# A change to a kernel

A Trainium2 kernel in raw Bass for eight cores. Each change is traced through the code before it is run; then its result is given, and at the end why.

## The reference

~~~python
import math
import jax, jax.numpy as jnp
from jax import lax
import numpy as np
D_MODEL = 1024
BATCH = 16
SEQ = 2048
DEPTH = 2
CHUNK = 64
N_MIXERS = 2
N_A = (DEPTH + 1) // 2
N_B = DEPTH // 2
CONV_W = 3
CONV_GROUPS = 16
HG_EXPAND = 128
HG_HEADS = D_MODEL // HG_EXPAND
HG_DV = D_MODEL // HG_HEADS
MEM_LEN = 256
X_HEADS = 4
X_HEAD_DIM = D_MODEL // X_HEADS
D_FF = ((8 * D_MODEL // 3 + 255) // 256) * 256
EPS = 1e-6
kernel_name = "hybrid_shortconv_hgrn2_memxattn"
def rmsnorm(x, g):
    xf = x.astype(jnp.float32)
    y = xf * lax.rsqrt(jnp.mean(xf * xf, axis=-1, keepdims=True) + EPS)
    return (y * g.astype(jnp.float32)).astype(x.dtype)
def short_conv_mixer(h, w_in, w_conv, w_out):
    s = h.shape[1]
    gb, gc, u = jnp.split(h @ w_in, 3, axis=-1)
    u = gc * u
    up = jnp.pad(u, ((0, 0), (CONV_W - 1, 0), (0, 0)))
    z = sum(w_conv[j] * up[:, j:j + s] for j in range(CONV_W))
    return (gb * z) @ w_out
def _gla_chunk_step(state, inp):
    q, k, v, logg = inp
    c = q.shape[2]
    b = jnp.cumsum(logg, axis=2)
    o_inter = jnp.einsum('bhtk,bhkv->bhtv', q * jnp.exp(b), state)
    tri = jnp.tril(jnp.ones((c, c), dtype=bool))
    dec = jnp.where(tri[None, None, :, :, None],
                    b[:, :, :, None, :] - b[:, :, None, :, :], -jnp.inf)
    attn = jnp.einsum('bhtk,bhsk,bhtsk->bhts', q, k, jnp.exp(dec))
    o_intra = jnp.einsum('bhts,bhsv->bhtv', attn, v)
    b_last = b[:, :, -1:, :]
    new_state = (jnp.exp(b_last[:, :, 0, :])[..., None] * state
                 + jnp.einsum('bhsk,bhsv->bhkv', k * jnp.exp(b_last - b), v))
    return new_state, o_inter + o_intra
def hgrn2_mixer(h, w_in, w_out, g_norm, lb):
    bsz, s, _ = h.shape
    q, f, i, og = jnp.split(h @ w_in, 4, axis=-1)
    q = jax.nn.silu(q.astype(jnp.float32))
    lbf = lb.astype(jnp.float32)
    g = lbf + (1.0 - lbf) * jax.nn.sigmoid(f.astype(jnp.float32))
    k = 1.0 - g
    logg = jnp.log(g)
    nc = s // CHUNK
    def to_chunks(t, d):
        return t.astype(jnp.float32).reshape(bsz, nc, CHUNK, HG_HEADS, d).transpose(1, 0, 3, 2, 4)
    xs = (to_chunks(q, HG_EXPAND), to_chunks(k, HG_EXPAND), to_chunks(i, HG_DV), to_chunks(logg, HG_EXPAND))
    s0 = jnp.zeros((bsz, HG_HEADS, HG_EXPAND, HG_DV), jnp.float32)
    _, o = lax.scan(_gla_chunk_step, s0, xs)
    o = o.transpose(1, 0, 3, 2, 4).reshape(bsz, s, HG_HEADS, HG_DV)
    o = rmsnorm(o, g_norm.reshape(HG_HEADS, HG_DV))
    o = o.reshape(bsz, s, D_MODEL).astype(h.dtype) * jax.nn.silu(og)
    return o @ w_out
def memory_cross_attn(h, mem_n, w_q, w_kv, w_o):
    bsz, s, _ = h.shape
    q = (h @ w_q).reshape(bsz, s, X_HEADS, X_HEAD_DIM)
    k, v = jnp.split(mem_n @ w_kv, 2, axis=-1)
    k = k.reshape(bsz, -1, X_HEADS, X_HEAD_DIM)
    v = v.reshape(bsz, -1, X_HEADS, X_HEAD_DIM)
    sc = jnp.einsum('bshd,bmhd->bhsm', q.astype(jnp.float32), k.astype(jnp.float32)) * (X_HEAD_DIM ** -0.5)
    p = jax.nn.softmax(sc, axis=-1).astype(h.dtype)
    o = jnp.einsum('bhsm,bmhd->bshd', p, v).reshape(bsz, s, D_MODEL)
    return o @ w_o
def swiglu(h, w_in, w_out):
    a, b = jnp.split(h @ w_in, 2, axis=-1)
    return (jax.nn.silu(a) * b) @ w_out
def setup_inputs(seed: int = 0) -> dict:
    key = jax.random.key(seed)
    ks = jax.random.split(key, 24)
    d = D_MODEL
    def w(k, shape, fan_in):
        return jax.random.normal(k, shape, jnp.float32) * fan_in ** -0.5
    def gain(k, shape):
        return 1.0 + 0.02 * jax.random.normal(k, shape, jnp.float32)
    return {
        "x": jax.random.normal(ks[0], (BATCH, SEQ, d), jnp.float32),
        "mem": jax.random.normal(ks[1], (BATCH, MEM_LEN, d), jnp.float32),
        "norm_mix": gain(ks[2], (DEPTH, d)),
        "conv_w_in": w(ks[3], (N_A, d, 3 * d), d),
        "conv_w": w(ks[4], (N_A, CONV_W, d), CONV_W),
        "conv_w_out": w(ks[5], (N_A, d, d), d),
        "hgrn_w_in": w(ks[6], (N_B, d, 4 * d), d),
        "hgrn_w_out": w(ks[7], (N_B, d, d), d),
        "hgrn_norm": gain(ks[8], (N_B, d)),
        "hgrn_lb": 0.5 * jax.random.normal(ks[9], (DEPTH, d), jnp.float32),
        "norm_xattn": gain(ks[10], (DEPTH, d)),
        "norm_mem": gain(ks[11], (DEPTH, d)),
        "xattn_w_q": w(ks[12], (DEPTH, d, d), d),
        "xattn_w_kv": w(ks[13], (DEPTH, d, 2 * d), d),
        "xattn_w_o": w(ks[14], (DEPTH, d, d), d),
        "norm_ffn": gain(ks[15], (DEPTH, d)),
        "ffn_w_in": w(ks[16], (DEPTH, d, 2 * D_FF), d),
        "ffn_w_out": w(ks[17], (DEPTH, D_FF, d), D_FF),
        "final_norm": gain(ks[18], (d,)),
    }
def reference(x, mem, norm_mix, conv_w_in, conv_w, conv_w_out, hgrn_w_in, hgrn_w_out, hgrn_norm, hgrn_lb,
              norm_xattn, norm_mem, xattn_w_q, xattn_w_kv, xattn_w_o, norm_ffn, ffn_w_in, ffn_w_out, final_norm):
    lb_all = jnp.cumsum(jax.nn.softmax(hgrn_lb.astype(jnp.float32), axis=0), axis=0)
    lb_all = lb_all - lb_all[0:1]
    for i in range(DEPTH):
        h = rmsnorm(x, norm_mix[i])
        if i % N_MIXERS == 0:
            j = i // N_MIXERS
            y = short_conv_mixer(h, conv_w_in[j], conv_w[j], conv_w_out[j])
        else:
            j = i // N_MIXERS
            y = hgrn2_mixer(h, hgrn_w_in[j], hgrn_w_out[j], hgrn_norm[j], lb_all[i])
        x = x + y
        h = rmsnorm(x, norm_xattn[i])
        x = x + memory_cross_attn(h, rmsnorm(mem, norm_mem[i]), xattn_w_q[i], xattn_w_kv[i], xattn_w_o[i])
        h = rmsnorm(x, norm_ffn[i])
        x = x + swiglu(h, ffn_w_in[i], ffn_w_out[i])
    return rmsnorm(x, final_norm)
~~~

## The kernel

This version passes the check below. Parts that the changes do not touch are left out, as marked.

~~~python
import numpy as np
from contextlib import ExitStack
import concourse.bass as bass
import concourse.mybir as mybir
from concourse.bass_utils import run_bass_kernel_spmd
F32 = mybir.dt.float32
BF16 = mybir.dt.bfloat16
ALU = mybir.AluOpType
AF = mybir.ActivationFunctionType
D = 1024
DFF = 2816
MEM = 256
EPS = 1e-6
NSLOT = 4
EPOCH = 4096
ENGINES = ("pe", "act", "dve", "pool", "sp")
class Op:
    __slots__ = ("eng", "fn", "reads", "writes", "dma", "idx", "waits", "signal", "count", "semkey")
    def __init__(self, eng, fn, reads, writes, dma):
        self.eng = eng
        self.fn = fn
        self.reads = tuple(reads)
        self.writes = tuple(writes)
        self.dma = dma
        self.waits = {}
        self.signal = False
        self.count = 0
        self.semkey = None
class Prog:
    def __init__(self):
        self.ops = []
    def add(self, eng, fn, reads=(), writes=(), dma=None):
        op = Op(eng, fn, reads, writes, dma)
        op.idx = len(self.ops)
        self.ops.append(op)
        return op
    def pe(self, fn, reads=(), writes=()):
        return self.add("pe", fn, reads, writes)
    def act(self, fn, reads=(), writes=()):
        return self.add("act", fn, reads, writes)
    def dve(self, fn, reads=(), writes=()):
        return self.add("dve", fn, reads, writes)
    def pool(self, fn, reads=(), writes=()):
        return self.add("pool", fn, reads, writes)
    def dma(self, q, stream, fn, reads=(), writes=()):
        return self.add(q, fn, reads, writes, dma=stream)
    def analyze(self, force_signal=()):
# ... lines 48 to 50 left out
        for op in self.ops:
# ... lines 52 to 64 left out
            for d in deps:
                a = self.ops[d]
                if a.dma is not None:
                    nd.append(d)
                    continue
                if op.dma is None and a.eng == op.eng and a.eng == "pe":
                    continue
                if d > best.get(a.eng, -1):
# ... lines 73 to 87 left out
        for op in self.ops:
            if not op.signal:
                continue
            if op.dma is not None:
                key = ("dma", op.dma)
                cnt[key] = cnt.get(key, 0) + 16
                op.count = cnt[key]
            else:
                r = raw.get(op.eng, 0)
                key = ("eng", op.eng, r // EPOCH)
# ... lines 98 to 119 left out
    def emit(self, sems, block, final_waits=()):
        per = {e: [o for o in self.ops if o.eng == e] for e in ENGINES}
        def run(name):
            def body(eng):
                for op in per[name]:
                    for k, v in op.waits.items():
                        eng.wait_ge(sems[k], v)
                    ins = op.fn(eng)
                    if op.signal:
                        ins.then_inc(sems[op.semkey], 16 if op.dma is not None else 1)
                if name == "sp":
                    for k, v in final_waits:
                        eng.wait_ge(sems[k], v)
            return body
# ... lines 134 to 138 left out
FFN_GROUPS = ((0, 8), (8, 8), (16, 6))
def layer_pieces(l):
    out = []
    if l % 2 == 0:
# ... lines 143 to 146 left out
        for p in range(2):
            out.append(("out", ("conv", p, 8), [("conv_w_out", j, 0, 8, p * 512, 512, 0)]))
    else:
        j = l // 2
        for p in range(4):
# ... lines 152 to 175 left out
def all_pieces():
    res = []
    for l in range(2):
        res.append(layer_pieces(l))
    return res
# ... lines 181 to 195 left out
def _fm(v):
    return np.asarray(v, np.float32).reshape(8, 128).T
CST_COLS = {}
def pack_consts(inputs):
    cols = []
    off = [0]
    def put(name, arr):
        CST_COLS[name] = (off[0], arr.shape[1])
        off[0] += arr.shape[1]
        cols.append(arr)
# ... lines 206 to 211 left out
    put("gn", _fm(inputs["hgrn_norm"][0]))
    for jj in range(3):
        put("cw%d" % jj, _fm(inputs["conv_w"][0][jj]))
    for jj in range(2):
        put("lb%d" % jj, _fm(inputs["hgrn_lb"][jj]))
    return np.ascontiguousarray(np.concatenate(cols, axis=1))
def const_tables():
    s = np.arange(128)
    tri = (s[:, None] <= s[None, :]).astype(np.float32)
    ident = np.eye(128, dtype=np.float32)
    return np.ascontiguousarray(np.concatenate([ident, tri], axis=1))
def build_program(S, NSEQ, nsub=6, final=True):
    NT = S // 512
    NL = S // 128
# ... lines 226 to 232 left out
    xd = nc.dram_tensor("xT", [NSEQ, D, S], F32, kind="ExternalInput").ap()
    md = nc.dram_tensor("memT", [NSEQ, D, MEM], F32, kind="ExternalInput").ap()
    wpd = nc.dram_tensor("wp", [npieces, 128, 8 * 512], F32, kind="ExternalInput").ap()
    cstd = nc.dram_tensor("cst", [128, ncst], F32, kind="ExternalInput").ap()
    ctabd = nc.dram_tensor("ctab", [128, 256], F32, kind="ExternalInput").ap()
    od = nc.dram_tensor("outT", [NSEQ, D, S], F32, kind="ExternalOutput").ap()
    P = Prog()
    es = ExitStack()
    sb = lambda name, shape, dt: es.enter_context(nc.sbuf_tensor(name, shape, dt))
    xT = sb("xT_sb", [128, 8, S], F32)
    hT = sb("hT_sb", [128, 8, S], BF16)
    aT = sb("aT_sb", [128, 8, S], BF16)
    slots = [sb("slot%d" % i, [128, 8, 512], BF16) for i in range(NSLOT)]
    NF, NB = 11, 12
    big = sb("F_sb", [128, NF, 512], F32)
# ... lines 248 to 275 left out
    psb = [es.enter_context(nc.psum_tensor("ps%d" % i, [128, 512], F32)) for i in range(8)]
    ps_state = {"n": 0}
    ps_state["ring"] = list(range(8))
    def nps():
        r = ps_state["ring"]
        b = r[ps_state["n"] % len(r)]
        ps_state["n"] += 1
        return b
    def cc(name, c=None):
        o, n = CST_COLS[name]
        if c is None:
            return cst[:, o:o + n]
        return cst[:, o + c:o + c + 1]
    P.dma("sp", "cst0", lambda e: e.dma_start(out=cst[:], in_=cstd), writes=["cst"])
    P.dma("sp", "cst1", lambda e: e.dma_start(out=ctab, in_=ctabd), writes=[("F", 10)])
    P.dve(lambda e: e.tensor_copy(out=identb[:], in_=ctab[:, 0:128]), reads=[("F", 10)], writes=["identb"])
    P.dve(lambda e: e.tensor_copy(out=maskb[:], in_=ctab[:, 128:256]), reads=[("F", 10)], writes=["maskb"])
# ... lines 293 to 303 left out
    def xtok(c, tt):
        return ("x", c, tt)
    def htok(tt):
        return ("h", tt)
    def atok(c, tt):
        return ("a", c, tt)
    def norm_squares(src_fn, N, reads, btmps, cs):
        for c in cs:
            bi = btmps[c % len(btmps)]
            P.act(lambda e, c=c, bi=bi: e.activation(out=Bp[bi][:, 0:N], in_=src_fn(c), func=AF.Square),
                  reads=[reads(c)], writes=[("B", bi)])
    def norm_sums(pb, N, btmps, cs):
        for c in cs:
            bi = btmps[c % len(btmps)]
            P.pe(lambda e, c=c, bi=bi: e.matmul(psb[pb][:, 0:N], lhsT=onesb[:], rhs=Bp[bi][:, 0:N],
                                                start=(c == 0), stop=(c == 7)),
                 reads=[("B", bi), "onesb"], writes=[("ps", pb)])
    def norm_root(N, ftmp, pb):
        P.act(lambda e: e.activation(out=Fp[ftmp][:, 0:N], in_=psb[pb][:, 0:N], func=AF.Ln,
                                     bias=EPS, scale=1.0 / D),
              reads=[("ps", pb)], writes=[("F", ftmp)])
        P.act(lambda e: e.activation(out=Fp[ftmp][:, 0:N], in_=Fp[ftmp][:, 0:N], func=AF.Exp, scale=-0.5),
              reads=[("F", ftmp)], writes=[("F", ftmp)])
    def norm_apply(src_fn, g_name, N, reads, out_fn, out_writes, ftmp, cs):
        for c in cs:
            P.dve(lambda e, c=c: e.scalar_tensor_tensor(out=out_fn(c), in0=src_fn(c), scalar=cc(g_name, c),
                                                        in1=Fp[ftmp][:, 0:N], op0=ALU.mult, op1=ALU.mult),
                  reads=[reads(c), ("F", ftmp), "cst"], writes=[out_writes(c)])
    def norm_scale(src_fn, g_name, N, reads, out_fn, out_writes, ftmp, pb):
        norm_root(N, ftmp, pb)
        norm_apply(src_fn, g_name, N, reads, out_fn, out_writes, ftmp, range(8))
    def norm_tile(src_fn, g_name, N, reads, out_fn, out_writes, ftmp, btmps):
        pb = nps()
        n = len(btmps)
        for c0 in range(0, 8, n):
            cs = range(c0, min(8, c0 + n))
            norm_squares(src_fn, N, reads, btmps, cs)
            norm_sums(pb, N, btmps, cs)
        norm_scale(src_fn, g_name, N, reads, out_fn, out_writes, ftmp, pb)
    pending = []
    def flush():
        while pending:
            pending.pop(0)()
    def norm_late(src_fn, g_name, N, reads, out_fn, out_writes, ftmp, after=None):
        btmps = list(range(8))
        norm_squares(src_fn, N, reads, btmps, range(8))
        def rest():
            pb = nps()
            norm_sums(pb, N, btmps, range(8))
            norm_scale(src_fn, g_name, N, reads, out_fn, out_writes, ftmp, pb)
            if after is not None:
                after()
        pending.append(rest)
    def out_stage(slot, stok, info, after_tile=None):
        _, p, nkc = info
        for tt in range(NT):
            ts = slice(tt * 512, (tt + 1) * 512)
            for mo in range(4):
                pb = nps()
                ca = p * 4 + mo
                for kc in range(nkc):
                    P.pe(lambda e, kc=kc, mo=mo, pb=pb, ts=ts: e.matmul(
                        psb[pb][:], lhsT=slot[:, kc, mo * 128:(mo + 1) * 128], rhs=aT[:, kc, ts],
                        start=(kc == 0), stop=(kc == nkc - 1)),
                        reads=[stok, atok(kc, tt)], writes=[("ps", pb)])
                P.dve(lambda e, ca=ca, pb=pb, ts=ts: e.tensor_tensor(out=xT[:, ca, ts], in0=psb[pb][:],
                                                                     in1=xT[:, ca, ts], op=ALU.add),
                      reads=[("ps", pb), xtok(ca, tt)], writes=[xtok(ca, tt)])
            if after_tile is not None:
                after_tile(tt)
    def norm_args(g_name, tt):
        ts = slice(tt * 512, (tt + 1) * 512)
        return (lambda c: xT[:, c, ts], g_name, 512, lambda c: xtok(c, tt), lambda c: hT[:, c, ts], lambda c: htok(tt))
    def norm_one(g_name, tt, late=None):
        args = norm_args(g_name, tt)
        if late is None:
            norm_tile(*args, ftmp=9 + tt % 2, btmps=list(range(8)))
        else:
            norm_late(*args, ftmp=late)
    def lagged(g_name, late):
        def hook(tt):
            if tt >= 1:
                norm_one(g_name, tt - 1)
            if tt == NT - 1:
                norm_one(g_name, tt, late)
        return hook
    vstate = {"n": 0}
    def conv_in(slot, stok, m, tts):
        for tt in tts:
            ts = slice(tt * 512, (tt + 1) * 512)
# ... lines 394 to 396 left out
            if tt == 0:
                P.pool(lambda e, vb=vb: e.memset(vb[:, 0:2], 0.0), writes=[vtk])
            else:
                P.pool(lambda e, vb=vb: e.tensor_copy(out=vb[:, 0:2], in_=car[:, m, :]), reads=[("car", m)], writes=[vtk])
            pbs = []
            for sec in range(3):
                pb = nps()
                pbs.append(pb)
                for kc in range(8):
                    P.pe(lambda e, kc=kc, sec=sec, pb=pb, ts=ts: e.matmul(
                        psb[pb][:], lhsT=slot[:, kc, sec * 128:(sec + 1) * 128], rhs=hT[:, kc, ts],
                        start=(kc == 0), stop=(kc == 7)),
                        reads=[stok, htok(tt)], writes=[("ps", pb)])
            pgb, pgc, pu = pbs
            fu, fz = 2 + (tt % 2), 4 + (tt % 2)
# ... lines 412 to 419 left out
            P.act(lambda e, vb=vb, fz=fz, m=m: e.activation(out=Fp[fz], in_=vb[:, 2:514], func=AF.Copy,
                                                            scale=cc("cw2", m)),
                  reads=[vtk, "cst"], writes=[("F", fz)])
            P.dve(lambda e, vb=vb, fz=fz, m=m: e.scalar_tensor_tensor(out=Fp[fz], in0=vb[:, 1:513],
# ... lines 424 to 430 left out
            P.dve(lambda e, pgb=pgb, fz=fz, m=m, ts=ts: e.tensor_tensor(out=aT[:, m, ts], in0=psb[pgb][:],
                                                                        in1=Fp[fz], op=ALU.mult),
                  reads=[("ps", pgb), ("F", fz)], writes=[atok(m, tt)])
    def conv_stage(take, free, after):
        held = [take() for _ in range(4)]
        k = 0
        for tts in ((0, 1), (2,), (3,)):
            for m in range(4):
                for tt in tts:
                    conv_in(*held[m], m, (tt,))
                    if k in after:
                        after[k]()
                    k += 1
                if tts == (3,):
                    free()
        for m in range(4, 8):
            conv_in(*take(), m, range(NT))
            free()
    def ffn_in(slot, stok, lc0):
        for tt in range(NT):
            if tt == 1:
                flush()
            ts = slice(tt * 512, (tt + 1) * 512)
            for l2 in range(2):
                pa, pbk = nps(), nps()
                for (pb, co) in ((pa, l2 * 128), (pbk, 256 + l2 * 128)):
                    for kc in range(8):
                        P.pe(lambda e, kc=kc, pb=pb, co=co, ts=ts: e.matmul(
                            psb[pb][:], lhsT=slot[:, kc, co:co + 128], rhs=hT[:, kc, ts],
                            start=(kc == 0), stop=(kc == 7)),
                            reads=[stok, htok(tt)], writes=[("ps", pb)])
                fs = 6 + ((2 * tt + l2) % 2)
                lc = lc0 + l2
# ... lines 464 to 468 left out
    def bfview(ap, n):
        return ap.rearrange("p a b -> p (a b)").bitcast(BF16).rearrange("p (c t) -> p c t", c=n)
    memf = big[:, 0:4, :].rearrange("p a (b t) -> p (a b) t", b=2)
    memn = bfview(big[:, 4:6, :], 8)
    kT = bfview(big[:, 6:8, :], 8)
    vT = bsm[:, 8:12, :].rearrange("p a (b t) -> p (a b) t", b=2)
    Mh = aT[:, 0:4, :].rearrange("p a (b t) -> p (a b) t", b=2)
    VW = aT[:, 4:8, :].rearrange("p a (b t) -> p (a b) t", b=2)
    PT = [bfview(big[:, 4 * i:4 * i + 4, :], 8) for i in range(2)]
    PT_tok = [[("F", 4 * i + j) for j in range(4)] for i in range(2)]
    Ex = [big[:, 8:10, :].rearrange("p a b -> p (a b)"),
          gqk[:, 0:2, :].rearrange("p a b -> p (a b)")[:, 0:2048].bitcast(F32)]
    Ex_tok = [[("F", 8), ("F", 9)], [("gq", 0), ("gq", 1)]]
    Pn = [gqk[:, 2 + i, 0:1024] for i in range(2)]
    def m_tok(c):
        return [atok(c // 2, 2 * (c % 2)), atok(c // 2, 2 * (c % 2) + 1)]
    def w_tok(j):
        return m_tok(8 + j)
    def xa_mem(seq):
        mv = md[seq].rearrange("(c p) t -> p c t", p=128)
        P.dma("sp", "mem", lambda e: e.dma_start(out=memf, in_=mv), writes=[("F", i) for i in range(4)])
    def xa_memnorm(l):
        norm_tile(lambda c: memf[:, c, :], "g_mem%d" % l, MEM, lambda c: ("F", c // 2),
                  lambda c: memn[:, c, :], lambda c: ("F", 4 + c // 4), ftmp=8, btmps=[8, 9, 10, 11])
    def copy_out(k, out, src, scale, reads, writes):
        if k % 2 == 0:
            P.act(lambda e: e.activation(out=out, in_=src, func=AF.Copy, scale=scale), reads=reads, writes=writes)
        elif scale == 1.0:
            P.dve(lambda e: e.tensor_copy(out=out, in_=src), reads=reads, writes=writes)
        else:
            P.dve(lambda e: e.tensor_scalar(out=out, in0=src, scalar1=scale, scalar2=None, op0=ALU.mult),
                  reads=reads, writes=writes)
    def xa_chan(slot, stok, p, dst, dtok, scale):
        for jj in range(2):
            pb = nps()
            for k2 in range(2):
                j = jj * 2 + k2
                for kc in range(8):
                    P.pe(lambda e, kc=kc, j=j, k2=k2, pb=pb: e.matmul(
                        psb[pb][:, k2 * 256:(k2 + 1) * 256], lhsT=slot[:, kc, j * 128:(j + 1) * 128], rhs=memn[:, kc, :],
                        start=(kc == 0 and k2 == 0), stop=(kc == 7 and k2 == 1)),
                        reads=[stok, ("F", 4), ("F", 5)], writes=[("ps", pb)])
            d0 = p * 4 + jj * 2
            copy_out(jj, dst[:, d0:d0 + 2, :].rearrange("p a b -> p (a b)"), psb[pb][:], scale, [("ps", pb)], dtok(d0))
    def xa_fold(slot, stok, p):
        for cq in range(4):
            c = p * 4 + cq
            for hp in range(2):
                pb = nps()
                for h2 in range(2):
                    h = hp * 2 + h2
                    for dd in range(2):
                        P.pe(lambda e, h=h, h2=h2, dd=dd, pb=pb, cq=cq: e.matmul(
                            psb[pb][:, h2 * 256:(h2 + 1) * 256], lhsT=slot[:, 2 * h + dd, cq * 128:(cq + 1) * 128],
                            rhs=kT[:, 2 * h + dd, :], start=(h2 == 0 and dd == 0), stop=(h2 == 1 and dd == 1)),
                            reads=[stok, ("F", 6), ("F", 7)], writes=[("ps", pb)])
                copy_out(hp, Mh[:, c, hp * 512:(hp + 1) * 512], psb[pb][:], 1.0, [("ps", pb)], m_tok(c))
    def xa_vw(slot, stok, p):
        for j in range(8):
            h, mc = j // 2, j % 2
            pb = nps()
            for dd in range(2):
                P.pe(lambda e, dd=dd, pb=pb, h=h, mc=mc: e.matmul(
                    psb[pb][:], lhsT=vT[:, 2 * h + dd, mc * 128:(mc + 1) * 128], rhs=slot[:, 2 * h + dd, :],
                    start=(dd == 0), stop=(dd == 1)),
                    reads=[stok, ("B", 8 + h)], writes=[("ps", pb)])
            copy_out(j, VW[:, j, p * 512:(p + 1) * 512], psb[pb][:], 1.0, [("ps", pb)], w_tok(j))
    def xa_stage(take, free, g_next):
        S_BANKS, T_BANKS, O_BANKS = [0, 1, 2, 3], [4, 5], [6, 7]
        ps_state["ring"] = list(range(8))
        scale = 1.0 / 16.0
        for p in range(2):
            xa_chan(*take(), p, kT, lambda d0: [("F", 6 + d0 // 4)], scale)
            free()
        for p in range(2):
            xa_fold(*take(), p)
            free()
            if p == 0:
                flush()
        NS = 4 * NT
        nout = {"n": 0}
        def scores(k):
            e_i = k % 2
            tt = k // 4
            tk = slice(k * 128, (k + 1) * 128)
            for hp in range(2):
                pb = S_BANKS[2 * e_i + hp]
                for c in range(8):
                    P.pe(lambda e, c=c, hp=hp, pb=pb: e.matmul(
                        psb[pb][:], lhsT=hT[:, c, tk], rhs=Mh[:, c, hp * 512:(hp + 1) * 512],
                        start=(c == 0), stop=(c == 7)),
                        reads=[htok(tt)] + m_tok(c), writes=[("ps", pb)])
            for hp in range(2):
                pb = S_BANKS[2 * e_i + hp]
                P.dve(lambda e, hp=hp, pb=pb: e.tensor_reduce(
                    out=xmx[e_i][:, 2 * hp:2 * hp + 2], in_=psb[pb][:].rearrange("p (h t) -> p h t", h=2),
                    axis=mybir.AxisListType.X, op=ALU.max, negate=True),
                    reads=[("ps", pb)], writes=[("xmx", e_i, hp)])
                for h2 in range(2):
                    h = 2 * hp + h2
                    P.act(lambda e, h=h, h2=h2, pb=pb: e.activation(
                        out=Ex[e_i][:, h * 256:(h + 1) * 256], in_=psb[pb][:, h2 * 256:(h2 + 1) * 256], func=AF.Exp,
                        bias=xmx[e_i][:, h:h + 1], scale=1.0, accum_out=xden[e_i][:, h:h + 1]),
                        reads=[("ps", pb), ("xmx", e_i, hp)], writes=Ex_tok[e_i] + [("xden", e_i)])
        def normalise(k):
            e_i = k % 2
            P.dve(lambda e: e.reciprocal(out=xden[e_i][:], in_=xden[e_i][:]), reads=[("xden", e_i)],
                  writes=[("xden", e_i)])
            rb = xden[e_i][:].unsqueeze(2).to_broadcast([128, 4, 256])
            P.pool(lambda e: e.tensor_tensor(out=Pn[e_i].rearrange("p (h t) -> p h t", h=4),
                                             in0=Ex[e_i].rearrange("p (h t) -> p h t", h=4), in1=rb, op=ALU.mult),
                   reads=Ex_tok[e_i] + [("xden", e_i)], writes=[("gk", e_i)])
        def turn(k):
            e_i, tt, s_ = k % 2, k // 4, k % 4
            pb = T_BANKS[k % 2]
            pv = psb[pb][:].bitcast(BF16)
            for j in range(8):
                P.pe(lambda e, j=j: e.transpose(pv[:, j * 128:(j + 1) * 128], Pn[e_i][:, j * 128:(j + 1) * 128], identb[:]),
                     reads=[("gk", e_i), "identb"], writes=[("ps", pb)])
            P.act(lambda e: e.activation(out=PT[tt % 2][:, :, s_ * 128:(s_ + 1) * 128],
                                         in_=pv[:, 0:1024].rearrange("p (j t) -> p j t", j=8), func=AF.Copy),
                  reads=[("ps", pb)], writes=PT_tok[tt % 2])
        def emit_out(tt, q):
            ts = slice(tt * 512, (tt + 1) * 512)
            for ca in (2 * q, 2 * q + 1):
                pb = O_BANKS[nout["n"] % 2]
                nout["n"] += 1
                for j in range(8):
                    P.pe(lambda e, j=j, ca=ca, pb=pb: e.matmul(
                        psb[pb][:], lhsT=VW[:, j, ca * 128:(ca + 1) * 128], rhs=PT[tt % 2][:, j, :],
                        start=(j == 0), stop=(j == 7)),
                        reads=PT_tok[tt % 2] + w_tok(j), writes=[("ps", pb)])
                P.dve(lambda e, ca=ca, pb=pb: e.tensor_tensor(out=xT[:, ca, ts], in0=psb[pb][:], in1=xT[:, ca, ts],
                                                              op=ALU.add),
                      reads=[("ps", pb), xtok(ca, tt)], writes=[xtok(ca, tt)])
            a = norm_args(g_next, tt)
            norm_squares(a[0], 512, a[3], list(range(8)), (2 * q, 2 * q + 1))
        LAG = 2
        for k in range(NS + LAG + 4):
            if k < NS:
                scores(k)
            if 2 <= k < 6:
                ps_state["ring"] = O_BANKS
                if k < 4:
                    xa_chan(*take(), k - 2, vT, lambda d0: [("B", 8 + d0 // 2)], 1.0)
                else:
                    xa_vw(*take(), k - 4)
                free()
            n = k - 4 - LAG
            m = n - 4
            if m >= 0:
                tt = m // 4
                a = norm_args(g_next, tt)
                if m % 4 == 0:
                    pb = T_BANKS[k % 2] if k >= NS + LAG else T_BANKS[(k + 1) % 2]
                    norm_sums(pb, 512, list(range(8)), range(8))
                    norm_root(512, 10, pb)
                norm_apply(*a, 10, (2 * (m % 4), 2 * (m % 4) + 1))
            if n >= 0:
                emit_out(n // 4, n % 4)
            if LAG - 1 <= k < NS + LAG - 1:
                normalise(k - LAG + 1)
            if LAG <= k < NS + LAG:
                turn(k - LAG)
        ps_state["ring"] = list(range(8))
        def rest():
            a = norm_args(g_next, NT - 1)
            pb = nps()
            norm_sums(pb, 512, list(range(8)), range(8))
            norm_scale(*a, 9, pb)
        pending.append(rest)
    def gla_stage(take, free):
        ps_state["ring"] = [0, 1, 2]
        for i in range(2):
            P.dve(lambda e, i=i: e.memset(gat[i], 0.0), writes=[("B", 8 + i)])
        XF = bsm[:, 10:12, :].rearrange("p a b -> p (a b)").bitcast(F32)
        TH = ((0, 1), (2, 3))
        LB, EM = (4, 5), (6, 7)
        SQ = ((8, 9), (10, 11))
# ... lines 648 to 650 left out
        def F(i):
            return XF if i == 11 else big[:, i, :]
        def ft(*ix):
            out = []
            for i in ix:
                out.extend([("B", 10), ("B", 11)] if i == 11 else [("F", i)])
            return out
        def pss():
            b = 3 + small["n"] % 2
            small["n"] += 1
            return b
        def pair(ix):
            return big[:, ix[0]:ix[0] + 2, :]
        def heads(ap):
            return ap.rearrange("p (h t) -> p h t", h=2)
        def fm_block(u, s, col):
            p, tt = units[u]
            slot, stk = wts[p][s]
            ts = slice(tt * 512, (tt + 1) * 512)
            pb = nps()
            for kc in range(8):
                P.pe(lambda e, kc=kc: e.matmul(psb[pb][:], lhsT=slot[:, kc, col:col + 128], rhs=hT[:, kc, ts],
                                               start=(kc == 0), stop=(kc == 7)),
                     reads=[stk, htok(tt)], writes=[("ps", pb)])
            return pb
        fbank = {}
        def d_f(u, h):
            fbank[h] = fm_block(u, 0, 256 + h * 128)
        def e_f(u, h):
            t, pb = TH[u % 2][h], fbank[h]
            P.act(lambda e: e.activation(out=F(t), in_=psb[pb][:], func=AF.Tanh, scale=0.5),
                  reads=[("ps", pb)], writes=ft(t))
        def d_q(u, h):
            t = SQ[u % 2][h]
            pb = fm_block(u, 0, h * 128)
            P.act(lambda e: e.activation(out=F(t), in_=psb[pb][:], func=AF.Silu),
                  reads=[("ps", pb)], writes=ft(t))
        def d_og(u, h):
            p, tt = units[u]
            ca = 2 * p + h
            pb = fm_block(u, 1, 256 + h * 128)
            P.act(lambda e: e.activation(out=aT[:, ca, tt * 512:(tt + 1) * 512], in_=psb[pb][:], func=AF.Silu),
                  reads=[("ps", pb)], writes=[atok(ca, tt)])
        def d_i(u, i):
            p, tt = units[u]
            par = u % 2
            slot, stk = wts[p][1]
            pb = nps()
            for t2 in range(2):
                tk = slice(tt * 512 + (2 * i + t2) * 128, tt * 512 + (2 * i + t2 + 1) * 128)
                for kc in range(8):
                    P.pe(lambda e, kc=kc, t2=t2, tk=tk: e.matmul(
                        psb[pb][:, t2 * 256:(t2 + 1) * 256], lhsT=hT[:, kc, tk], rhs=slot[:, kc, 0:256],
                        start=(kc == 0 and t2 == 0), stop=(kc == 7 and t2 == 1)),
                        reads=[stk, htok(tt)], writes=[("ps", pb)])
            P.dve(lambda e: e.tensor_copy(out=gv[par][:, i, :], in_=psb[pb][:]),
                  reads=[("ps", pb)], writes=[("B", 2 + 2 * par + i)])
        def logs(u):
            p, tt = units[u]
            for h in range(2):
                hd = 2 * p + h
                P.act(lambda e, h=h, hd=hd: e.activation(out=F(LB[h]), in_=F(TH[u % 2][h]), func=AF.Ln,
                                                         scale=half[:, hd:hd + 1], bias=hbias[:, hd:hd + 1]),
                      reads=ft(TH[u % 2][h]) + ["half", "hbias"], writes=ft(LB[h]))
        def scan(u, h):
            P.dve(lambda e: e.tensor_tensor_scan(out=F(LB[h]), data0=F(LB[h]),
                                                 data1=zcol[:, 0:1].to_broadcast([128, 512]), initial=0.0,
                                                 op0=ALU.add, op1=ALU.add),
                  reads=ft(LB[h]) + ["zcol"], writes=ft(LB[h]))
        def centre(u):
# ... lines 721 to 728 left out
            if tt > 0:
                P.pool(lambda e: e.tensor_tensor(out=gdm[g][:, :, 0], in0=gbm[g][:, :, 0], in1=gcar[:], op=ALU.add),
                      reads=[("gbm", g), "gcar"], writes=[("gdm", g)])
            else:
                P.pool(lambda e: e.memset(gdm[g][:, :, 0], 0.0), writes=[("gdm", g)])
            P.pool(lambda e: e.tensor_tensor(out=gcar[:], in0=lb[:, :, 511], in1=gbm[g][:, :, 3], op=ALU.subtract),
                  reads=ft(*LB) + [("gbm", g)], writes=["gcar"])
        def shift(u):
            g = u % 3
            lb = pair(LB)
            bb = gbm[g][:].rearrange("p h c -> p (h c)").unsqueeze(2).to_broadcast([128, 8, 128])
            lbv = lb.rearrange("p h (c t) -> p (h c) t", c=4)
            P.pool(lambda e: e.tensor_tensor(out=lbv, in0=lbv, in1=bb, op=ALU.subtract),
                   reads=ft(*LB) + [("gbm", g)], writes=ft(*LB))
        def powers(u):
            p, tt = units[u]
            par, g = u % 2, u % 3
            P.act(lambda e: e.activation(out=pair(EM), in_=pair(LB), func=AF.Exp, scale=-1.0),
                  reads=ft(*LB), writes=ft(*EM))
            P.dve(lambda e: e.scalar_tensor_tensor(out=gk[par], in0=pair(TH[par]), scalar=1.0, in1=pair(EM),
                                                   op0=ALU.subtract, op1=ALU.mult),
                  reads=ft(*(TH[par] + EM)), writes=[("gk", par)])
            P.act(lambda e: e.activation(out=pair(LB), in_=pair(LB), func=AF.Exp), reads=ft(*LB), writes=ft(*LB))
            P.act(lambda e: e.activation(out=gdm[g][:], in_=gdm[g][:], func=AF.Exp),
                  reads=[("gdm", g)], writes=[("gdm", g)])
        def queries(u):
            p, tt = units[u]
            par = u % 2
            for h in range(2):
                hd = 2 * p + h
                P.dve(lambda e, h=h, hd=hd: e.scalar_tensor_tensor(out=gq[par][:, h, :], in0=F(SQ[par][h]),
                                                                   scalar=nhalf[:, hd:hd + 1], in1=F(LB[h]),
                                                                   op0=ALU.mult, op1=ALU.mult),
                      reads=ft(SQ[par][h], LB[h]) + ["nhalf"], writes=[("gq", par)])
        def decay(u, c):
            g = u % 3
            dd = gdm[g][:, :, c].unsqueeze(2).to_broadcast([128, 2, 128])
            P.dve(lambda e: e.tensor_tensor(out=heads(gTb[:, c, :]), in0=heads(gU[:]), in1=dd, op=ALU.mult),
                  reads=["gU", ("gdm", g)], writes=[("gTb", c)])
            P.pool(lambda e: e.tensor_tensor(out=heads(gT[:]), in0=heads(gU[:]), in1=dd, op=ALU.mult),
                   reads=["gU", ("gdm", g)], writes=["gT"])
        obank = {}
        def gain(u, c):
            o, pb = (c % 2) * 256, obank[c // 2]
            P.dve(lambda e: e.tensor_tensor(out=gU[:], in0=psb[pb][:, o:o + 256], in1=gT[:], op=ALU.add),
                  reads=[("ps", pb), "gT"], writes=["gU"])
# ... lines 775 to 806 left out
        def outer(u, i):
            par = u % 2
            pb = obank[i] = 5 if i == 0 else pss()
            for c2 in range(2):
                c = 2 * i + c2
                for h in range(2):
                    j = c2 * 2 + h
                    P.pe(lambda e, j=j, c=c, h=h: e.matmul(
                        psb[pb][:, j * 128:(j + 1) * 128], lhsT=gkt[:, c * 2 + h, :],
                        rhs=gv[par][:, c // 2, (c % 2) * 256 + h * 128:(c % 2) * 256 + (h + 1) * 128],
                        start=(j == 0), stop=(j == 3)),
                        reads=[("B", 6), ("B", 7), ("B", 2 + 2 * par + c // 2)], writes=[("ps", pb)])
        def reads_out(u, c):
            par, tt = u % 2, units[u][1]
            i, c2 = c // 2, c % 2
            po = 6 + i
            first = (tt == 0 and c == 0)
            for h in range(2):
                j = h * 2 + c2
                P.pe(lambda e, j=j, h=h: e.matmul(
                    psb[po][:, j * 128:(j + 1) * 128],
                    lhsT=gv[par][:, i, c2 * 256 + h * 128:c2 * 256 + (h + 1) * 128],
                    rhs=gat[i][:, j, :], start=(c2 == 0 and h == 0), stop=False),
                    reads=[("B", 2 + 2 * par + i), ("B", 8 + i)], writes=[("ps", po)])
            if first:
                return
            for h in range(2):
                j = h * 2 + c2
                P.pe(lambda e, j=j, h=h: e.matmul(
                    psb[po][:, j * 128:(j + 1) * 128], lhsT=gTb[:, c, h * 128:(h + 1) * 128],
                    rhs=gq[par][:, h, c * 128:(c + 1) * 128], start=False, stop=(c2 == 1 and h == 1)),
                    reads=[("gTb", c), ("gq", par)], writes=[("ps", po)])
        def square(i):
            P.act(lambda e: e.activation(out=Bp[i], in_=psb[6 + i][:], func=AF.Square),
                  reads=[("ps", 6 + i)], writes=[("B", i)])
        ssb = {}
        def sumsq(i):
            ssb[i] = pq = pss()
            P.pe(lambda e: e.matmul(psb[pq][:], lhsT=onesb[:], rhs=Bp[i], start=True, stop=True),
                 reads=[("B", i), "onesb"], writes=[("ps", pq)])
        def close(u, i):
            p, tt = units[u]
            r, pq = EM[i], ssb[i]
            P.act(lambda e: e.activation(out=F(r), in_=psb[pq][:], func=AF.Ln, bias=EPS, scale=1.0 / 128.0),
                  reads=[("ps", pq)], writes=ft(r))
            P.act(lambda e: e.activation(out=F(r), in_=F(r), func=AF.Exp, scale=-0.5), reads=ft(r), writes=ft(r))
            tk = slice(tt * 512 + i * 256, tt * 512 + (i + 1) * 256)
            P.pool(lambda e: e.tensor_tensor(out=heads(F(r)), in0=aT[:, 2 * p:2 * p + 2, tk], in1=heads(F(r)), op=ALU.mult),
                   reads=[atok(2 * p, tt), atok(2 * p + 1, tt)] + ft(r), writes=ft(r))
        def finish(u, i):
            p, tt = units[u]
            r = EM[i]
            tk = slice(tt * 512 + i * 256, tt * 512 + (i + 1) * 256)
            for h in range(2):
                P.dve(lambda e, h=h: e.scalar_tensor_tensor(out=aT[:, 2 * p + h, tk],
                                                            in0=psb[6 + i][:, h * 256:(h + 1) * 256],
                                                            scalar=cc("gn", 2 * p + h),
                                                            in1=F(r)[:, h * 256:(h + 1) * 256],
                                                            op0=ALU.mult, op1=ALU.mult),
                      reads=[("ps", 6 + i), "cst"] + ft(r), writes=[atok(2 * p + h, tt)])
        def start_state(u):
            if units[u][1] == 0:
                P.dve(lambda e: e.memset(gT[:], 0.0), writes=["gT"])
            else:
                decay(u, 0)
        NU = len(units)
        def period(n):
            def at(k):
                return k if 0 <= k < NU else None
            b, m, d, e = at(n - 1), at(n), at(n + 1), at(n + 2)
            if m is not None:
# ... lines 878 to 891 left out
            if e is not None:
                p1 = units[e][0]
                if p1 not in wts:
                    if wts:
                        free(2)
                    wts[p1] = (take(), take())
                d_f(e, 0)
            if m is not None:
# ... lines 900 to 907 left out
            if n == -2:
                flush()
            if b is not None:
                sumsq(1)
# ... lines 912 to 952 left out
        for n in range(-2, NU + 1):
            period(n)
        free(2)
        ps_state["ring"] = list(range(8))
    steps = []
    outs = []
    pidx0 = [0, len(pcs[0])]
    SUBOF = {"conv_in": 0, "gla": 0, "xa": 1, "ffn_in": 2}
# ... lines 961 to 965 left out
    def load_tile(seq, tt, reads=()):
        ts = slice(tt * 512, (tt + 1) * 512)
        P.dma("sp", "xin%d" % tt, lambda e: e.dma_start(out=xT[:, :, ts], in_=xv[seq][:, :, ts]),
              reads=list(reads), writes=[xtok(c, tt) for c in range(8)])
    def load_early(seq, tt):
        ts = slice(tt * 512, (tt + 1) * 512)
        P.dma("sp", "xe%d" % tt, lambda e: e.dma_start(out=xe[tt], in_=xv[seq][:, :, ts]), writes=xe_all[tt])
    def norm_early(tt):
        ts = slice(tt * 512, (tt + 1) * 512)
        norm_tile(lambda c: xe[tt][:, c, :], "g_mix0", 512, xe_tok[tt], lambda c: hT[:, c, ts], lambda c: htok(tt),
                  ftmp=tt % 2, btmps=list(range(8)))
    def load_first(seq):
        for c in range(8):
            P.dma("sp", "xc%d" % c, lambda e, c=c: e.dma_start(out=xT[:, c, 0:512], in_=xd[seq, c * 128:(c + 1) * 128, 0:512]),
                  writes=[xtok(c, 0)])
        load_tile(seq, 1)
        refill(reads=[xtok(0, 1)])
        for tt in range(2, NT):
            load_tile(seq, tt, reads=[("slot", 3)])
        for tt in range(2):
            norm_one("g_mix0", tt)
    for seq in range(NSEQ):
        if seq == 0:
            steps.append((None, lambda s, t: load_first(0)))
        def fin_args(tt):
            ts = slice(tt * 512, (tt + 1) * 512)
            return (lambda c: xT[:, c, ts], "g_fin", 512, lambda c: xtok(c, tt), lambda c: xT[:, c, ts],
                    lambda c: xtok(c, tt))
        def store(tt, seq=seq):
            ts = slice(tt * 512, (tt + 1) * 512)
            outs.append(P.dma("sp", "out%d" % tt, lambda e: e.dma_start(out=ov[seq][:, :, ts], in_=xT[:, :, ts]),
                              reads=[xtok(c, tt) for c in range(8)], writes=[("out", seq, tt)]))
        def fin_hook(tt, seq=seq, store=store, fin_args=fin_args):
            if tt == 0 and seq + 1 < NSEQ:
                norm_early(1)
            if tt >= 1:
                norm_tile(*fin_args(tt - 1), ftmp=tt % 2, btmps=list(range(8)))
                store(tt - 1)
            if tt == NT - 1:
                if seq + 1 < NSEQ:
                    def after():
                        store(tt)
                        for t2 in (2, 3, 0, 1):
                            load_tile(seq + 1, t2)
                    norm_late(*fin_args(tt), ftmp=10, after=after)
                else:
                    norm_tile(*fin_args(tt), ftmp=0, btmps=list(range(8)))
                    store(tt)
        def early_hook(tt):
            if tt == NT - 1:
                norm_early(0)
        subs = []
        for l in range(2):
            for j, (kind, info, _) in enumerate(pcs[l]):
                sub = SUBOF.get(kind)
                if kind == "out":
                    sub = {"conv": 0, "hgrn": 0, "xa": 1, "ffn": 2}[info[0]]
                gsub = l * 3 + sub
                if gsub >= nsub:
                    continue
                if not subs or subs[-1][0] != gsub:
                    subs.append((gsub, l, sub, []))
                subs[-1][3].append((pidx0[l] + j, kind, info))
        def gname_of(k):
            _, l, sub, _ = subs[k]
            return ["g_mix%d", "g_xa%d", "g_ffn%d"][sub] % l
        for k, (gsub, l, sub, plist) in enumerate(subs):
            last_sub = (k == len(subs) - 1)
            gpieces = []
            for ip, (pi, kind, info) in enumerate(plist):
                last = (ip == len(plist) - 1)
                if kind == "conv_in":
                    gpieces.append(pi)
                    if len(gpieces) == 8:
                        after = {0: flush, 5: (lambda: norm_one("g_mix0", 2)), 9: (lambda: norm_one("g_mix0", 3))}
                        steps.append((tuple(gpieces), lambda take, free, after=after: conv_stage(take, free, after)))
                elif kind == "out":
                    hook = None
                    if last and last_sub:
                        hook = fin_hook
                    elif last:
                        g = gname_of(k + 1)
                        hook = lagged(g, 9 if sub == 0 else 7)
                    elif sub == 0:
                        steps.append((None, lambda s, t, seq=seq: xa_mem(seq)))
                        def hook(tt, l=l):
                            if tt == NT - 1:
                                xa_memnorm(l)
                    elif last_sub and ip == len(plist) - 2 and seq + 1 < NSEQ:
                        hook = early_hook
                    steps.append((pi, lambda s, t, info=info, hook=hook: out_stage(s, t, info, hook)))
                elif kind == "ffn_in":
                    steps.append((pi, lambda s, t, lc0=info: ffn_in(s, t, lc0)))
                    if last_sub and ip + 1 < len(plist) and plist[ip + 1][1] == "out" and ip == len(plist) - 3 and seq + 1 < NSEQ:
                        steps.append((None, lambda s, t, seq=seq: (load_early(seq + 1, 0), load_early(seq + 1, 1))))
                elif kind == "xa":
                    gpieces.append(pi)
                    if len(gpieces) == 8:
                        steps.append((tuple(gpieces), lambda take, free, g=gname_of(k + 1): xa_stage(take, free, g)))
                elif kind == "gla":
                    gpieces.append(pi)
                    if len(gpieces) == 8:
                        steps.append((tuple(gpieces), gla_stage))
    order = []
    for st in steps:
        if st[0] is None:
            continue
        order.extend(st[0] if isinstance(st[0], tuple) else (st[0],))
    feed = {"issued": 0, "taken": 0, "freed": 0}
    def refill(reads=(), limit=None):
        while feed["issued"] < len(order) and feed["issued"] < (feed["freed"] + NSLOT if limit is None else limit):
            k = feed["issued"]
            pi, slot = order[k], slots[k % NSLOT]
            P.dma("pool", "w%d" % (k % NSLOT), lambda e, pi=pi, slot=slot: e.dma_start(
                out=slot[:].rearrange("p a b -> p (a b)"), in_=wpd[pi]), reads=list(reads), writes=[("slot", k % NSLOT)])
            feed["issued"] += 1
    def take():
        k = feed["taken"]
        feed["taken"] += 1
        return slots[k % NSLOT], ("slot", k % NSLOT)
    def free(n=1):
        feed["freed"] += n
        refill()
    refill(limit=1)
    for st in steps:
        if st[0] is None:
            st[1](None, None)
        elif isinstance(st[0], tuple):
            st[1](take, free)
        else:
            st[1](*take())
            free()
    P.analyze(force_signal=outs)
    sems = {k: es.enter_context(nc.semaphore("s_" + "_".join(str(x) for x in k))) for k in P.semkeys}
# ... lines 1100 to 1104 left out
_CACHE = {}
def kernel(**inputs):
    inputs = {k: np.asarray(v) for k, v in inputs.items()}
    x = inputs["x"]
    B, S, _ = x.shape
# ... lines 1110 to 1127 left out
~~~

## The check

Each version is built for the chip and then run in the instruction-level simulator with its race detector on. The run must end, and the outputs must be finite and agree with the reference within bounds. A version can fail by a data race, a semaphore race, a deadlock, NaN or inf, wrong values, a read of memory that it has not written, or a refusal by the build. The simulator fills memory that was never written with NaN and refuses most reads of bytes that still belong to an earlier tile.

## Change 1, to the kernel above

~~~diff
--- before.py
+++ after.py
@@ -498,7 +498,7 @@
         else:
             P.dve(lambda e: e.tensor_scalar(out=out, in0=src, scalar1=scale, scalar2=None, op0=ALU.mult),
                   reads=reads, writes=writes)
-    def xa_chan(slot, stok, p, dst, dtok, scale):
+    def xa_chan(slot, stok, p, dst, dtok, scale, alt):
         for jj in range(2):
             pb = nps()
             for k2 in range(2):
@@ -509,7 +509,7 @@
                         start=(kc == 0 and k2 == 0), stop=(kc == 7 and k2 == 1)),
                         reads=[stok, ("F", 4), ("F", 5)], writes=[("ps", pb)])
             d0 = p * 4 + jj * 2
-            copy_out(jj, dst[:, d0:d0 + 2, :].rearrange("p a b -> p (a b)"), psb[pb][:], scale, [("ps", pb)], dtok(d0))
+            copy_out(jj * alt, dst[:, d0:d0 + 2, :].rearrange("p a b -> p (a b)"), psb[pb][:], scale, [("ps", pb)], dtok(d0))
     def xa_fold(slot, stok, p):
         for cq in range(4):
             c = p * 4 + cq
@@ -522,7 +522,7 @@
                             psb[pb][:, h2 * 256:(h2 + 1) * 256], lhsT=slot[:, 2 * h + dd, cq * 128:(cq + 1) * 128],
                             rhs=kT[:, 2 * h + dd, :], start=(h2 == 0 and dd == 0), stop=(h2 == 1 and dd == 1)),
                             reads=[stok, ("F", 6), ("F", 7)], writes=[("ps", pb)])
-                copy_out(hp, Mh[:, c, hp * 512:(hp + 1) * 512], psb[pb][:], 1.0, [("ps", pb)], m_tok(c))
+                copy_out(0, Mh[:, c, hp * 512:(hp + 1) * 512], psb[pb][:], 1.0, [("ps", pb)], m_tok(c))
     def xa_vw(slot, stok, p):
         for j in range(8):
             h, mc = j // 2, j % 2
@@ -538,13 +538,11 @@
         ps_state["ring"] = list(range(8))
         scale = 1.0 / 16.0
         for p in range(2):
-            xa_chan(*take(), p, kT, lambda d0: [("F", 6 + d0 // 4)], scale)
+            xa_chan(*take(), p, kT, lambda d0: [("F", 6 + d0 // 4)], scale, 0)
             free()
         for p in range(2):
             xa_fold(*take(), p)
             free()
-            if p == 0:
-                flush()
         NS = 4 * NT
         nout = {"n": 0}
         def scores(k):
@@ -607,10 +605,13 @@
         for k in range(NS + LAG + 4):
             if k < NS:
                 scores(k)
+            if k == 1:
+                ps_state["ring"] = T_BANKS
+                flush()
             if 2 <= k < 6:
                 ps_state["ring"] = O_BANKS
                 if k < 4:
-                    xa_chan(*take(), k - 2, vT, lambda d0: [("B", 8 + d0 // 2)], 1.0)
+                    xa_chan(*take(), k - 2, vT, lambda d0: [("B", 8 + d0 // 2)], 1.0, 1)
                 else:
                     xa_vw(*take(), k - 4)
                 free()
~~~

### Trace

1. The hunks in order.
 - `xa_chan` gains a parameter `alt`.
 - Its copy selector becomes `jj * alt`. It touches the destination `kT` (F 6, 7) or `vT` (B 8..11) and the PSUM bank from `nps()`.
 - `xa_fold` passes selector 0 to `copy_out` and touches `Mh` in aT.
 - The kT calls pass `alt=0`, and the `flush()` after fold piece 0 is removed.
 - In the k loop, at k == 1, the ring becomes `T_BANKS` and `flush()` runs. It sits after `scores(1)` and before `normalise(0)`.
 - The vT calls pass `alt=1`.

2. Call shapes for `alt`. `xa_chan(*take(), p, kT, ..., scale, 0)` expands to slot, stok, p, dst, dtok, scale, alt, which is seven values for seven parameters. The vT calls supply the same seven with scale 1.0 and alt 1. No other call is printed, so no name is left unbound.

3. Selector 0 for kT. With jj = 0 and 1, `k % 2 == 0` holds both times, so ACT runs `activation(func=AF.Copy, scale=1/16)`. Before, jj = 1 used DVE `tensor_scalar` with the same multiplier. The source is one fp32 PSUM bank and the destination is bf16 SBUF, which ScalarE may read and write. The tokens `("ps", pb)` and `("F", 6 + d0 // 4)` are unchanged, so PE reads of kT in the fold still depend on these copies. For vT, `jj * 1` leaves the old alternation. Arithmetic and ordering both hold.

4. Selector 0 for the fold. For c = 0..7 and hp = 0, 1, ACT copies bank pb into `Mh[:, c, hp*512:...]` with write token `m_tok(c)`. `scores` reads `m_tok(c)` for every c. The only effect is two copies per c queued on ACT, which PE may outrun until the eight-bank ring wraps; the `("ps", pb)` dependency then holds it back. This suspicion ends there.

5. What does `flush()` run? The last mixer output piece has `hook = lagged(g, 9 if sub == 0 else 7)`. The stage before xa is sub 0 in both layers, so `late` = 9. At tt = NT - 1 = 3 (S = 2048), `norm_one(g, 3, 9)` calls `norm_late(*args, ftmp=9)`. The squares go to B 0..7 at once; `rest` is appended to `pending`. `rest` does `nps()`, `norm_sums`, then `norm_scale(..., ftmp=9, pb)`, which writes `Fp[9]` and then hT tile 3. The diff leaves the 9 in place.

6. Are the inputs of `rest` still intact at k = 1? The squares lie in B 0..7. Between the hook and k = 1 the xa stage writes F 6, 7 (kT), aT (Mh), and, in scores, xmx, xden, F 8, 9 and gq 0, 1. vT starts at k = 2 and goes to B 8..11. The next squares into B 0..7 come from `emit_out`, first at n = k - 6 = 0, so k = 6. The squares survive.

7. Is hT tile 3 written before it is used? Scores for tt = 3 begin at k = 12. k = 0 and 1 read `htok(0)`. The flush at k = 1 writes `htok(3)` long before k = 12, so that move is sound. The later use of `hT` by `norm_apply` for the next norm starts at m = 0, k = 10, on tile 0.

8. Which bank does the flush take? The ring is [4, 5], so pb is 4 or 5. Scores 0 and 1 use banks 0..3. The first `turn` is at k = 2 on `T_BANKS[0]` = 4. If pb = 4, the transposes carry a write on `("ps", 4)` after the ACT `Ln` read of it, so the token asks for a wait. The dependency scan is partly left out, but its tokens name the conflict. At k = 2 the ring becomes `O_BANKS`. The eight sums form one group with start at c = 0, so no other group is open in the bank. No bank fault appears.

9. Does `ftmp=9` still point at free space at k = 1? The lines: `Ex = [big[:, 8:10, :].rearrange("p a b -> p (a b)"), ...]` and `Ex_tok = [[("F", 8), ("F", 9)], ...]`. Ex[0] is 2 × 512 = 1024 fp32 columns. Heads 0 and 1 (columns 0..511) fill F 8, and heads 2 and 3 (columns 512..1023) fill F 9. The definition of `Fp` is left out, but its token is `("F", 9)`, and `big` is named F_sb with 11 rows of 512, the same rows that `F(i)` and the tokens use.

10. Program order for the first trips.
 - k = 0: `scores(0)` with e_i = 0 writes exp values into F 8 and F 9 and the sums into xden[0]. `normalise` needs k >= LAG - 1 = 1, so nothing consumes them yet.
 - k = 1: `scores(1)` writes Ex[1] in gqk. Then `flush()` runs `norm_root(512, 9, pb)`: `Ln` writes `Fp[9][:, 0:512]`, and `Exp` with scale -0.5 rewrites it. All 512 columns of F 9 now hold 1/rms of tile 3's tokens. DVE reads them for hT.
 - Still k = 1: `normalise(1 - 2 + 1)` = `normalise(0)` reads Ex[0] over all four heads and multiplies by 1/xden[0].
 Heads 2 and 3 of token block 0 are therefore built from tile 3's rms factors instead of exponentials.

11. Is this a race or only a wrong order? `norm_root` declares write `("F", 9)`, and `scores(0)` and `normalise(0)` declare `Ex_tok[0]`, which includes F 9. The accesses are ordered: ACT exp, ACT Ln/Exp, Pool multiply. The order is fixed and holds the wrong data. No NaN follows: 1/rms is finite and positive and xden is at least near 1, because the maximum is subtracted.

12. Does the damage reach the output? `Pn[0]` goes through `turn(0)` into PT[0] columns 0..127, then `emit_out(0, q)` adds VW times PT to xT. True weights sum to 1 per head. The replaced ones are roughly a constant near 1/rms divided by xden for all 256 memory rows, so their sum is several times 1 and bears no relation to the scores. The first 128 tokens of each sequence are hit in heads 2 and 3, in both layers. In the old code the flush ran before `scores(0)`, when F 9 was free.

13. Middle and last trips. At k = 8, `scores(8)` fills Ex[0] and `normalise(8)` runs at k = 9 with nothing on F 9 between. From k = 10, `norm_root(512, 10, pb)` uses F 10, outside Ex. At the end `rest` uses F 9 with no scores left. Only the k = 1 flush collides. Slots: eight takes and eight frees remain, so no feed stall arises.

14. Weighing. The selector changes, the bank choice and the hT timing all close. The F 9 overwrite happens on every schedule, is ordered by tokens and stays finite. The forecast is a run that ends with wrong values in the first token block; the exact bounds are not printed, but the attention weights of half the heads there are replaced outright.

Verdict before the run: it gives wrong values (chance of passing: 4 in 100).

### Result

The version gave wrong values.

~~~text
output 0 (16, 2048, 1024): relative error 9.070e-02 (under 2e-2 is asked for); farthest at (6, 23, 444): -2.0832667350769043 for 1.4060683250427246
~~~

## Trying a fix

Steps 9 to 12 found it: the flush at k == 1 overwrites F 9 inside Ex[0]. The message's farthest element, (6, 23, 444), is token 23, within block 0's 128 tokens. The deferred norm needs a scratch row outside Ex; F 10 is idle until k = 10.

~~~diff
--- before.py
+++ after.py
@@ -1047,5 +1047,5 @@
                     elif last:
                         g = gname_of(k + 1)
-                        hook = lagged(g, 9 if sub == 0 else 7)
+                        hook = lagged(g, 10 if sub == 0 else 7)
                     elif sub == 0:
                         steps.append((None, lambda s, t, seq=seq: xa_mem(seq)))
~~~

The deferred root for tile 3 now goes to F 10. Printed xa lines put memf, memn, kT, PT and Ex in F 0 to F 9, so both heads' exponentials survive until normalise(0). The next user of F 10 is norm_root at k = 10, ordered by its token. No allocation or semaphore stream is added. The remaining risk is a left-out line that uses F 10, or a second fault behind the 9.070e-02 error. Chance of passing: 94 in 100.

The patched version passed the check.

The patched version passes, which confirms that moving the late norm's scratch row from F 9 to F 10 cures the fault; the patched version was not run on a chip. Nothing of the change is given up: the flush stays at k == 1 and the copy selectors stay as changed. The run does not test the selectors or the flush position alone. That `Fp[10]` is row F 10 rests on a left-out definition. Of the two `Ex` buffers only Ex[0] lies in F 8 and F 9, since Ex[1] is a view of `gqk`; the exponentials that the patch saves are those of heads 2 and 3 of token block 0.

## Why change 1 failed

The deciding rule is the code's own buffer map and program order: a scratch row may be written only when no value in it still waits for its reader. The tokens order the accesses to a row but do not say whose value it should hold. The starting kernel used the same F 9 safely, because its flush stood between the two fold pieces, before `scores(0)`.

A chip keeping that order would compute the same wrong weights (not run).

The trace in hindsight. The forecast before the run was right. Steps 9 and 10 decided it and hold. Step 9 inferred the left-out `Fp` definition from its token, and steps 8 and 11 rested on dependency lines partly left out; the results agree with all three. Step 12's "several times 1" was an estimate, and neither it nor the layer-by-layer damage is isolated by the runs. The first result settles the doubt of step 14 about the bounds. The trace named no second fault, and the patched version showed none.

To carry over. When deferred work is moved later in a stage, list the scratch rows it writes and check each against what is live at the new place, including values already written but not yet consumed. Dependency tokens can order such an overwrite without making it right.
